# A change to a kernel

A Trainium2 kernel in raw Bass. Each change is traced through the code before it is run; then its result is given, and at the end why.

## The inputs

From the reference program:

~~~python
D_MODEL = 2048
BATCH = 1
SEQ = 256
DEPTH = 1
CTX_LEN = 256
GRID_W = 64
ATTN_HEADS = 8
ATTN_HEAD_DIM = 64
ATTN_VALUE_DIM = 2 * ATTN_HEAD_DIM
ATTN_WIDTH = ATTN_HEADS * ATTN_VALUE_DIM
QK_WIDTH = 2 * ATTN_HEADS * ATTN_HEAD_DIM
ROPE_THETA = 10000.0
Q_BLOCK = 128
POOL_WINDOWS = (2, 4, 8, 16)
POOL_GROUPS = len(POOL_WINDOWS)
POOL_WIDTH = D_MODEL // 2
POOL_GROUP_DIM = POOL_WIDTH // POOL_GROUPS
N_BRANCHES = 2
D_FF = 4 * D_MODEL
EPS = 1e-6
Q_OFF = 0
K_OFF = Q_OFF + QK_WIDTH
V_OFF = K_OFF + QK_WIDTH
P_OFF = V_OFF + ATTN_WIDTH
G_OFF = P_OFF + POOL_WIDTH
IN_WIDTH = G_OFF + N_BRANCHES * D_MODEL
DEPTH_2 = 2
N_MIXERS = 3
HEAD_DIM = 64
ROPE_DIM = HEAD_DIM // 4
ROPE_THETA_2 = 500000.0
NORM_EPS = 1e-5
A_HEADS = D_MODEL // HEAD_DIM
A_KV_HEADS = A_HEADS // 8
A_GROUP = A_HEADS // A_KV_HEADS
A_WIDTH = A_HEADS * HEAD_DIM
A_KV_WIDTH = A_KV_HEADS * HEAD_DIM
A_IN = 2 * A_WIDTH + 2 * A_KV_WIDTH
A_WINDOW = 128
A_QBLOCK = 128
B_HEADS = D_MODEL // HEAD_DIM
def setup_inputs(seed=0):
    out = dict(first_inputs(seed))
    for name, value in second_inputs(seed + 1).items():
        if name != "x":
            out[name + "_2"] = value
    return out
def setup_inputs(seed=0):
    import zlib
    import numpy as np
    out = dict(_drawn_inputs(seed))
    spreads = {}
    factors = {'q_norm_w': 4.414,
     'k_norm_w': 3.638,
     'lambda_q1': 8.0,
     'lambda_q2': 3.935,
     'norm_w_2': 8.0,
     'final_norm_w_2': 2.784,
     'a_sinks_2': 8.0,
     'b_cmp_k_pos_2': 8.0,
     'b_cmp_k_w1_2': 3.632,
     'b_cmp_k_w2_2': 3.637,
     'b_cmp_v_pos_2': 6.603}
    for name, (base, spread) in spreads.items():
        noise = np.random.default_rng([zlib.crc32(name.encode()), seed]).standard_normal(out[name].shape)
        drawn = base * np.exp(spread * noise) if base else spread * noise
        out[name] = __import__('jax').numpy.asarray(drawn.astype(out[name].dtype))
    for name, factor in factors.items():
        out[name] = (out[name] * factor).astype(out[name].dtype)
    return out
~~~

## The kernel

This version passes the check below. Parts that the changes do not touch are left out, as marked.

~~~python
from contextlib import ExitStack
import concourse.bass as bass
import concourse.mybir as mybir
import numpy as np
F32, F32R, I32 = mybir.dt.float32, mybir.dt.float32r, mybir.dt.int32
ACT = mybir.ActivationFunctionType
ALU = mybir.AluOpType
AX = mybir.AxisListType
P = 128
D = 2048
KT = D // P
NW = 512
UK = 4
L = 256
T = L // P
# ... lines 16 to 19 left out
HD = 64
# ... lines 21 to 29 left out
UNIT, GROUP = {}, {}
# ... lines 31 to 39 left out
FRONT_PRODUCTS = [(b, rows) for b, (name, _) in enumerate(FRONT) for rows in range(2 if name in "kv" else 1)]
# ... lines 41 to 64 left out
BUILD = {}
_b = 0
for _name, _nb in BUILDS:
    BUILD[_name] = _b
# ... lines 69 to 83 left out
def plus(base, step, i):
    return base if i is None else base + step * i
def dit_kernel(nc, a, out):
    ctx = ExitStack()
    sb = lambda n, s, d=F32: ctx.enter_context(nc.sbuf_tensor(n, s, d))
    sem = lambda n: ctx.enter_context(nc.semaphore(n))
    v3 = lambda ap, n: ap.rearrange("p (t n) -> p t n", n=n)
    raw = sb("raw", [P, 4, UK, NW])
    whi = sb("whi", [P, 2, UK, NW], F32R)
    wlo = sb("wlo", [P, 2, UK, NW], F32R)
    xhi = sb("xhi", [P, KT, L], F32R)
    xlo = sb("xlo", [P, KT, L], F32R)
    with nc.sbuf_tensor("hhi", [P, 8, L], F32R) as hhi, nc.sbuf_tensor("hlo", [P, 8, L], F32R) as hlo:
        pass
    qkv = sb("qkv", [P, 10240])
    with nc.sbuf_tensor("front", [P, 8192], F32), nc.sbuf_tensor("ghi", [P, KT, L], F32R) as ghi, \
            nc.sbuf_tensor("glo", [P, KT, L], F32R) as glo:
        pass
    with nc.sbuf_tensor("front2", [P, 12288], F32), nc.sbuf_tensor("chi", [P, 4, L], F32R) as chi, \
            nc.sbuf_tensor("clo", [P, 4, L], F32R) as clo:
        pass
    arena = sb("arena", [P, 16384])
    res, rows, big = arena[:, 0:4096], arena[:, 4096:8192], arena[:, 8192:16384]
# ... lines 107 to 143 left out
    band = rows[:, 2048:4096].rearrange("p (s g n) -> p s g n", s=2, g=4)
# ... lines 145 to 147 left out
    prob = v3(rows[:, 0:1024], NW)
    probT = rows[:, 1792:2304]
    slab2 = v3(rows[:, 3072:3840], P)
    slab = v3(rows[:, 1024:1792], P)
    slabT = rows[:, 2304:3072]
    orow, osq = v3(rows[:, 3840:4096], VD), sb("osq", [P, VD])[:, :]
# ... lines 154 to 157 left out
    mix_tile = lambda kt: 2 * (kt // 4) + kt % 2 + 8 * (kt % 4 // 2)
    ga_b, gm_b = qkv[:, 4096:6144], qkv[:, 6144:8192]
    gate_sum = (qkv[:, 8192:8704], qkv[:, 8832:9344])
    hid = v3(rows[:, 0:2048], W1)
# ... lines 162 to 180 left out
    ATTN["a"].update(
        qT=queries_of(qT_a), kT=(kT_a, kT_a), gate=qkv[:, 6144:7168], half=4 * [qkv[:, 7168:8192]], norm=qkv[:, 9216:9472],
        norm_w=qkv[:, 7168:7424].rearrange("p (t n) -> p t n", t=T),
        prob=[rows[:, 1040 * n:1040 * (n + 1)] for n in range(2)], probT=(rows[:, 2080:3104], qkv[:, 8192:9216]),
        o=8 * [rows[:, 3104:3616]], v=lambda g, u, k: kv_a[:, k, 256 + g * HD:256 + (g + 1) * HD],
        masks=(causal[:, 0:P], windowed))
    half_b = [big[:, 3072:4096]] + [qT_b[:, 1024 * n:1024 * (n + 1)] for n in range(3)]
    ATTN["b"].update(
        qT=queries_of(qT_b), kT=(kTs, kTw), gate=qkv[:, 9216:10240], half=half_b, norm=tab[:, 384:640],
        norm_w=z2[:, 0, 0:256].rearrange("p (t n) -> p t n", t=T),
        prob=[rows[:, 1024 * n:1024 * (n + 1)] for n in range(2)], probT=(rows[:, 2048:3072], rows[:, 3072:4096]),
# ... lines 192 to 196 left out
    w1c = v3(rows, 256)
# ... lines 198 to 205 left out
    acc = ctx.enter_context(nc.psum_tensor("acc", [P, 4, NW], F32))
# ... lines 207 to 211 left out
    hi_ready, lo_ready = sem("hi_ready"), sem("lo_ready")
# ... lines 213 to 215 left out
    hi_rounded, xt_ready = sem("hi_rounded"), sem("xt_ready")
# ... lines 217 to 253 left out
    def front_destination(p):
        b, rows = FRONT_PRODUCTS[p % 12]
        name, j = FRONT[b]
        return front_out[name, rows][:, :, j * NW:(j + 1) * NW]
    def front_done(eng, p):
        (quarter, n) = divmod(p, 12)
        b, rows = FRONT_PRODUCTS[n]
        if FRONT[b][0] in "kv" and rows == 0:
# ... lines 262 to 265 left out
    def chained(eng, signal):
        count = [0, 0]
        def link(ins, i=None):
            count[0] += 1
            ins.then_inc(signal, 1)
            eng.wait_ge(signal, plus(count[0], count[1], i))
        def looped(per, turns):
            count[1] = per
            start = count[0]
            def end():
                assert count[0] - start == per, (count[0] - start, per)
                count[0], count[1] = start + per * turns, 0
# ... lines 278 to 281 left out
    def _(sp):
        count = {"load": 0, "plain": 0, "mod": 0, "sum": 0}
        def load(kind, src, narrow=False):
# ... lines 285 to 287 left out
            if n >= 4:
                before = LOADS[0:n - 3]
                if before[-1] == "plain":
                    sp.wait_ge(lo_ready, 2 * before.count("plain"))
# ... lines 292 to 357 left out
        for t, half, through, n in ((0, 0, final_act, 1), (0, 1, final_act, 2), (1, 0, final_dve, 1), (1, 1, final_act, 3)):
            cols = slice(half * W1, (half + 1) * W1)
# ... lines 360 to 363 left out
    def _(pool):
# ... lines 365 to 385 left out
        def root_of_output(n, i=None):
            pool.wait_ge(mean_ready, plus(n + 1, 3, i))
            pool.tensor_tensor(rstd_o, mean_o, neghalf[:, 0:1], ALU.pow).then_inc(rstd_ready, 1)
        def root(n, width, i=None, per=0, first=0):
            pool.wait_ge(mean_ready, plus(n + 1, per, i))
            at = slice(first, first + width)
            pool.tensor_tensor(rstd[:, at], mean[:, at], neghalf[:, 0:width], ALU.pow).then_inc(rstd_ready, 1)
        root(RMS["rows"], 2)
# ... lines 394 to 398 left out
        pool.wait_ge(turned, BUILD["mix"])
# ... lines 400 to 417 left out
        for t in range(T):
            root(RMS["mlp"] + t, 1, first=t)
        pool.wait_ge(xt_ready, BUILD["hidden"])
# ... lines 421 to 452 left out
    def _(act):
# ... lines 454 to 456 left out
        def split_halves(first, n, i=None, per=0, loads=0):
            loads = loads or per
            for k, half in ((h // 2, h % 2) for h in range(first, first + n)):
                if k < UNITS:
                    n = LOAD_OF_UNIT[k]
                    if half == 0:
                        act.wait_ge(raw_in[n % 4], plus(16 * (n // 4 + 1), 4 * loads, i))
                    if k >= 2:
                        act.wait_ge(units_used, plus(2 * k - 3 + half, 2 * per, i))
                    on = slice(half * UK // 2, (half + 1) * UK // 2)
                    act.activation(whi[:, k % 2, on], raw[:, n % 4, on], ACT.Copy).then_inc(hi_ready, 1)
        def split(u, n, i=None, per=0, loads=0):
            split_halves(2 * u, 2 * n, i, per, loads)
        def group_done(last, i=None, per=0):
            act.wait_ge(units_used, plus(2 * last + 2, 2 * per, i))
        def banks(g):
            return acc[:, 2 * (g % 2):2 * (g % 2) + 2, :]
        def build(g, k, dst, scale=None, shift=None, i=None, per=0):
            bank = turn[:, g % 2, :]
            act.wait_ge(turned, plus(g + 1, per, i))
            out2 = dst[:, k:k + 2, :].rearrange("p k n -> p (k n)")
            if scale is None:
                act.activation(out2, bank, ACT.Copy).then_inc(hi_rounded, 1)
            elif shift is None:
                for n in range(2):
                    ins = act.activation(dst[:, k + n, :], bank[:, n * L:(n + 1) * L], ACT.Copy, scale=scale(k + n))
                ins.then_inc(hi_rounded, 1)
            else:
                if g % 8 >= 2:
                    act.wait_ge(xt_ready, g - 1)
# ... lines 487 to 490 left out
                act.activation(out2, mtmp[:, g % 2, :], ACT.Copy).then_inc(hi_rounded, 1)
# ... lines 492 to 512 left out
        def front_build(n):
            quarter, rows, pair = n // 4, n // 2 % 2, n % 2
            scale, shift = ((scale_x, shift_x), (scale_ctx, shift_ctx))[rows]
            dst = (xhi[:, 4 * quarter + 2 * pair:4 * quarter + 2 * pair + 2, :], chi[:, 2 * pair:2 * pair + 2, :])[rows]
            act.wait_ge(turned, n + 1)
            act.wait_ge(cond_ready, quarter + 1)
            if n >= 2:
                act.wait_ge(xt_ready, n - 1)
            if rows:
                act.wait_ge(units_used, 16 * quarter)
            for c in range(2):
                kt = 4 * quarter + 2 * pair + c
                ins = act.activation(mtmp[:, n % 2, c * L:(c + 1) * L], turn[:, n % 2, c * L:(c + 1) * L], ACT.Identity,
                                     scale=scale[:, kt:kt + 1], bias=shift[:, kt:kt + 1])
            link(ins)
            act.activation(dst.rearrange("p k n -> p (k n)"), mtmp[:, n % 2, :], ACT.Copy).then_inc(hi_rounded, 1)
# ... lines 529 to 572 left out
        u0, g0 = UNIT["att"], GROUP["att"]
        def copy_pool(g):
            act.wait_ge(y_done, g + 1)
            for d in range(2):
                ins = act.activation(dT[:, 2 * g + d, :], acc[:, 3, d * L:(d + 1) * L], ACT.Copy,
# ... lines 578 to 590 left out
        for h in range(HEADS1):
            act.wait_ge(slab_turned, 1 + (h + 1))
            act.activation(slabT, aux_flat[:, 0:768], ACT.Copy).then_inc(slabT_ready, 1)
            def exponentials(t):
                act.wait_ge(max1, plus(t + 1, T, h))
# ... lines 596 to 599 left out
            def copy_probs(t):
                act.wait_ge(attn_turned, plus(t + 1, T, h))
                act.activation(probT, aux[:, 0, :], ACT.Copy).then_inc(attnT_ready, 1)
            def copy_output(t):
                act.wait_ge(head_out, plus(t + 1, T, h))
                act.activation(orow[:, t, :], acc[:, 2, 0:VD], ACT.Copy).then_inc(head_sq, 1)
# ... lines 606 to 628 left out
        def build_mix(i):
            for g in (2 * i, 2 * i + 1):
                build(BUILD["mix"] + g, mix_tile(2 * g), ghi, lambda k: 0.5)
        u0 = UNIT["up"]
# ... lines 633 to 637 left out
        def squares(n, group, junk, tiles=range(T)):
            cols = slice(n * NW, (n + 1) * NW)
            for t in tiles:
                if len(tiles) == 1 and t == 0:
                    act.wait_ge(first_rows_added, 1 if group < GROUP["mlp"] else 2)
# ... lines 643 to 646 left out
        def build_rows(g, t, k, dst):
            act.wait_ge(turned, BUILD["mlp"] + g + 1)
            if g >= 2:
                act.wait_ge(xt_ready, BUILD["mlp"] + g - 1)
# ... lines 651 to 655 left out
            act.activation(dst[:, k:k + 4, t * P:(t + 1) * P], v3(mtmp[:, g % 2, :], P), ACT.Copy).then_inc(hi_rounded, 1)
# ... lines 657 to 663 left out
        u0 = 2 * UNIT["mlp"]
# ... lines 665 to 673 left out
        for g in range(4, 8):
            build(BUILD["mlp"] + g, 2 * g, xhi, lambda k: scale_x[:, k:k + 1], lambda k: shift_x[:, k:k + 1])
            if g < 6:
                split_halves(u0 + g, 1)
        def quarter(e, u0, b0, loads=16):
# ... lines 679 to 681 left out
            def hidden(g):
                build(b0 + g, 2 * g, hhi, i=e, per=4)
# ... lines 684 to 693 left out
            for n in range(4):
                split(u0 + 10 + 2 * n, 1, e, 16, loads)
                if e is None and n:
                    for g in (2 * n - 2, 2 * n - 1):
                        build(BUILD["a"] + g, 2 * g, xhi, norm_a)
                split(u0 + 11 + 2 * n, 1, e, 16, loads)
            if e is not None:
# ... lines 701 to 710 left out
        with act.Fori(0, 4) as e:
            quarter(e, UNIT["mlp"], BUILD["hidden"], loads=20)
        with act.Fori(0, 3) as e:
            quarter(e, UNIT["mlp"] + 4 * 16, BUILD["hidden"] + 4 * 4)
        quarter(None, UNIT["mlp"] + 7 * 16, BUILD["hidden"] + 7 * 4)
# ... lines 716 to 721 left out
        u0 = UNIT["a_in"]
        for g in range(5):
            if g == 0:
                split(u0 + 2, 1)
                for n in (6, 7):
                    build(BUILD["a"] + n, 2 * n, xhi, norm_a)
# ... lines 728 to 741 left out
        def attention(name):
# ... lines 743 to 766 left out
            def gate_tanhs(g):
                act.wait_ge(acc_freed, GROUP[at["z"]] + g + 1)
                act.wait_ge(taken, r0 + 2 * g)
                act.activation(at["gate"], at["half"][g], ACT.Tanh).then_inc(gate_tanh, 1)
# ... lines 771 to 796 left out
        for i in range(3, 16):
            split(UNIT["a_out"] + i + 2, 1)
            for g in NEXT_ROWS.get(i, ()):
                build(BUILD["b"] + g, 2 * g, xhi, norm_b)
        u0, g0 = UNIT["b_att"], GROUP["b_att"]
        for n in range(4):
            if n == 0:
                split(u0 + 2, 1)
                for g in (6, 7):
                    build(BUILD["b"] + g, 2 * g, xhi, norm_b)
# ... lines 807 to 813 left out
            if n < 3:
                scaled(kv6[:, :, n * NW:(n + 1) * NW], banks(g0 + n), ACT.Copy, norm).then_inc(acc_freed, 1)
            else:
                act.activation(gT, banks(g0 + 3)[:, 0, 0:L], ACT.Copy).then_inc(gT_ready, 1)
# ... lines 818 to 846 left out
        for u in range(16):
            split(u0 + 13 + u + 2, 1)
            if u == 0:
                act.wait_ge(gates_turned, 1)
                scaled(gate_b, v3(banks(g0 + 3)[:, 1, 0:L], P)[:, :, 0:B_GATES], ACT.Sigmoid, norm).then_inc(acc_freed, 1)
            if u in STEPS:
                step(*STEPS[u])
            if u % 4 == 3:
                group_done(u0 + 13 + u)
                scaled(q2[:, :, u // 4 * NW:(u // 4 + 1) * NW], banks(g0 + u // 4), ACT.Copy, norm_q).then_inc(acc_freed, 1)
# ... lines 857 to 861 left out
        for t in range(T):
# ... lines 863 to 865 left out
            for half in range(t, 2):
                part = rows3[:, t, half * W1:(half + 1) * W1]
                act.activation(part, part, ACT.Copy, scale=rstd[:, t:t + 1]).then_inc(final_act, 1)
    @block.vector
    def _(dve):
# ... lines 871 to 873 left out
        def split_halves(first, n, i=None, per=0):
            for k, half in ((h // 2, h % 2) for h in range(first, first + n)):
                if k < UNITS:
                    on = slice(half * UK // 2, (half + 1) * UK // 2)
                    dve.wait_ge(hi_ready, plus(2 * k + 1 + half, 2 * per, i))
                    dve.tensor_tensor(wlo[:, k % 2, on], raw[:, LOAD_OF_UNIT[k] % 4, on], whi[:, k % 2, on].bitcast(F32), ALU.subtract)\
                       .then_inc(lo_ready, 1)
        def split(u, n, i=None, per=0):
            split_halves(2 * u, 2 * n, i, per)
        def group_done(last, i=None, per=0):
            dve.wait_ge(units_used, plus(2 * last + 2, 2 * per, i))
        def banks(g):
            return acc[:, 2 * (g % 2):2 * (g % 2) + 2, :]
        def build(g, k, hi, lo, scale=None, shift=False, i=None, per=0):
            dve.wait_ge(hi_rounded, plus(g + 1, per, i))
            bank = turn[:, g % 2, :]
            flat = lambda x: x[:, k:k + 2, :].rearrange("p k n -> p (k n)")
            if shift:
                dve.tensor_tensor(flat(lo), mtmp[:, g % 2, :], flat(hi).bitcast(F32), ALU.subtract).then_inc(xt_ready, 1)
            elif scale is None:
                dve.tensor_tensor(flat(lo), bank, flat(hi).bitcast(F32), ALU.subtract).then_inc(xt_ready, 1)
            else:
                for n in range(2):
                    ins = dve.scalar_tensor_tensor(lo[:, k + n, :], bank[:, n * L:(n + 1) * L], scale(k + n),
                                                   hi[:, k + n, :].bitcast(F32), ALU.mult, ALU.subtract)
                ins.then_inc(xt_ready, 1)
# ... lines 900 to 912 left out
        def first_norm(t0):
            dve.wait_ge(rstd_ready, t0 // T + 1)
            for i in range(t0, t0 + T):
                part = arena[:, i * D:(i + 1) * D]
                dve.tensor_scalar(part, part, rstd[:, i:i + 1], None, ALU.mult).then_inc(normed, 1)
# ... lines 918 to 935 left out
        def front_build(n):
            to = 2 * (n % 2) + (0 if n // 2 % 2 else 4 * (n // 4))
            hi, lo = (chi, clo) if n // 2 % 2 else (xhi, xlo)
            dve.wait_ge(hi_rounded, n + 1)
            flat = lambda x: x[:, to:to + 2, :].rearrange("p k n -> p (k n)")
            dve.tensor_tensor(flat(lo), mtmp[:, n % 2, :], flat(hi).bitcast(F32), ALU.subtract).then_inc(xt_ready, 1)
# ... lines 942 to 946 left out
        def tables():
# ... lines 948 to 967 left out
            for part in (6.28125, 0.0019350051879882812, 3.0199159819567e-07):
                link(dve.scalar_tensor_tensor(ang, angk, -part, ang, ALU.mult, ALU.add))
# ... lines 970 to 993 left out
        def sum_rows(total, c, k, tiles, i=None):
            n = LOAD_OF_SUM[c]
            if tiles[0] == 0:
                dve.wait_ge(raw_in[n % 4], plus(16 * (n // 4 + 1), 80, i))
            for kk in tiles:
                kt = UK * k + kk
                x = cflat[:, 2 * kt:2 * kt + 1]
                if kt == 0:
                    ins = dve.tensor_scalar(total, raw[:, n % 4, kk], x, None, ALU.mult)
                else:
                    ins = dve.scalar_tensor_tensor(total, raw[:, n % 4, kk], x, total, ALU.mult, ALU.add)
                if kk < UK - 1:
                    link(ins, i)
            if tiles[-1] == UK - 1:
                ins.then_inc(cond_summed, 1)
                dve.wait_ge(cond_summed, plus(c + 1, 4, i))
        norm_summed = 0
        def sum_for_norm(count):
            for c in range(norm_summed, norm_summed + count):
                if c >= 8 and c % 4 == 0:
                    dve.wait_ge(norm_columns, c // 4 - 1)
                sum_rows(norm_sums[c // 4], SUM["norm"] + c, c % 4, range(UK))
# ... lines 1016 to 1058 left out
        u0 = UNIT["att"]
# ... lines 1060 to 1063 left out
        def head(h, i, last=False):
            def maximum(t):
                dve.wait_ge(scores1, plus(t + 1, T, h))
                link(dve.tensor_reduce(lam[:, 0:2], turn[:, :, :], AX.X, ALU.max), i)
                dve.tensor_scalar(lam[:, 0:2], lam[:, 0:2], -(HD ** -0.5), None, ALU.mult).then_inc(max1, 1)
            def probabilities(t):
                dve.wait_ge(exp1, 1 + (plus(t + 1, T, h)))
# ... lines 1071 to 1074 left out
            def output(t):
                root = RMS["att1"] + (2 if last else 3) + t
                dve.wait_ge(head_sq, 1 + (plus(t + 1, T, h)))
# ... lines 1078 to 1080 left out
                dve.wait_ge(rstd_ready, plus(root, 3, h))
# ... lines 1082 to 1086 left out
            if not last:
                dve.wait_ge(slab_turned, 1 + plus(1, 1, h))
# ... lines 1089 to 1093 left out
            if not last:
                prepare(h + 1, i, plus(RMS["att1"] + 2, 3, h))
# ... lines 1096 to 1117 left out
        def add_condition(b):
# ... lines 1119 to 1121 left out
            part = (ga_b, gm_b)[b // 4][:, (b % 4) * NW:(b % 4 + 1) * NW]
            dve.tensor_tensor(part, aux[:, 1 if b < 4 else b % 2, :], part, ALU.add).then_inc(modcol_taken, 1)
        def build_mix(i):
            for g in (2 * i, 2 * i + 1):
                build(BUILD["mix"] + g, mix_tile(2 * g), ghi, glo, lambda k: 0.5)
        def split_and_sum(u, c):
            for half in range(2):
                sum_rows(gate_sum[c // 4 % 2], SUM["gates"] + c, c % 4, (2 * half, 2 * half + 1))
                split_halves(2 * u + half, 1)
        for i in range(4):
# ... lines 1132 to 1134 left out
            def gated_sum(n, dst):
                for t in range(T):
                    ins = dve.scalar_tensor_tensor(dst[:, t, :], gates[:, t, ga[n]], 1.0, acc[:, 2 * n + t, :], ALU.add, ALU.mult)
# ... lines 1138 to 1180 left out
        def norm_rows(t, n):
            part = slice(n * NW, (n + 1) * NW)
            dve.wait_ge(rstd_ready, RMS["mlp"] + t + 1)
            dve.tensor_scalar(rows3[:, t, part], res3[:, t, part], rstd[:, t:t + 1], None, ALU.mult).then_inc(normed, 1)
        def build_rows(g, t, k):
            tok = slice(t * P, (t + 1) * P)
            dve.wait_ge(hi_rounded, BUILD["mlp"] + g + 1)
            dve.tensor_tensor(xlo[:, k:k + 4, tok], v3(mtmp[:, g % 2, :], P), xhi[:, k:k + 4, tok].bitcast(F32), ALU.subtract)\
               .then_inc(xt_ready, 1)
# ... lines 1190 to 1194 left out
        split_halves(2 * UNIT["mlp"], 1)
# ... lines 1196 to 1200 left out
        split_halves(2 * UNIT["mlp"] + 1, 1)
        mean_of_blocks(1, 4 + 4 * T, EPS1)
        split_halves(2 * UNIT["mlp"] + 2, 1)
# ... lines 1204 to 1206 left out
        split_halves(2 * UNIT["mlp"] + 3, 1)
# ... lines 1208 to 1211 left out
        for g in range(4, 8):
            build(BUILD["mlp"] + g, 2 * g, xhi, xlo, shift=True)
            if g < 6:
                split_halves(2 * UNIT["mlp"] + g, 1)
        norm_a = lambda k: cols2[:, V_NORM_A + k:V_NORM_A + k + 1]
        norm_b = lambda k: cols2[:, V_NORM_B + k:V_NORM_B + k + 1]
        def quarter(e, u0, g0, b0, s0, last=False, conditions=False):
            def split_with_condition(u, k):
                for half in range(2):
                    split_halves(2 * u + half, 1, e, 16)
                    if conditions:
                        sum_rows(cond_sum[:, bass.ds(e * NW, NW)], SUM["mlp"] + k, k, (2 * half, 2 * half + 1), e)
            def square(n):
                dve.wait_ge(acc_freed, plus(g0 + n + 1, 6, e))
                part = hid[:, :, n * NW:(n + 1) * NW]
                dve.tensor_tensor(part, part, part, ALU.mult).then_inc(squared, 1)
            def hidden(g):
                build(b0 + g, 2 * g, hhi, hlo, i=e, per=4)
# ... lines 1230 to 1247 left out
            for n in range(4):
# ... lines 1249 to 1252 left out
                if last and n:
                    for g in (2 * n - 2, 2 * n - 1):
                        build(BUILD["a"] + g, 2 * g, xhi, xlo, norm_a)
# ... lines 1256 to 1258 left out
                part = yacc[:, :, cols]
                if n == 0:
                    dve.wait_ge(zeroed, 1)
                dve.tensor_tensor(part, banks(n), part, ALU.add).then_inc(acc_freed, 1)
                if last:
                    dve.wait_ge(modcol_taken, 1 + CONDITIONS1 + 8)
                    dve.wait_ge(acc_freed, g0 + 2 + n + 1)
                    link(dve.tensor_tensor(part, part, bc(gm_b[:, cols].unsqueeze(1), [P, T, NW]), ALU.mult))
                    dve.tensor_tensor(res3[:, :, cols], res3[:, :, cols], part, ALU.add).then_inc(res_done, 1)
# ... lines 1268 to 1276 left out
        with dve.Fori(0, 4) as e:
            end = looped(12, 4)
            quarter(e, UNIT["mlp"], GROUP["mlp"], BUILD["hidden"], 0, conditions=True)
            end()
        with dve.Fori(0, 3) as e:
            quarter(e, UNIT["mlp"] + 4 * 16, GROUP["mlp"] + 4 * 6, BUILD["hidden"] + 4 * 4, 8)
        quarter(None, UNIT["mlp"] + 7 * 16, GROUP["mlp"] + 7 * 6, BUILD["hidden"] + 7 * 4, 14, last=True)
        split(UNIT["a_in"] + 2, 1)
        for g in (6, 7):
            build(BUILD["a"] + g, 2 * g, xhi, xlo, norm_a)
# ... lines 1287 to 1319 left out
        def attention(name):
# ... lines 1321 to 1325 left out
            def half_gate(g):
                group_done(UNIT[at["z"]] + 4 * g + 3)
                dve.wait_ge(norm_copied, z0 // KVG + 1)
                dve.tensor_tensor(v3(at["half"][g], L), acc[:, 2:4, :].rearrange("p b (c n) -> p (b c) n", c=2),
                                  bc(at["norm"].unsqueeze(1), [P, 4, L]), ALU.mult).then_inc(acc_freed, 1)
            def gate(g):
                dve.wait_ge(gate_tanh, z0 + g + 1)
                link(dve.scalar_tensor_tensor(at["gate"], at["gate"], 1.0, at["half"][g], ALU.add, ALU.mult))
            def maxima(q):
# ... lines 1335 to 1342 left out
                for c in range(2):
                    for u in range(2):
                        k = 2 * c + u
                        h = g * HG + 4 * i + 2 * u + c
                        dve.tensor_tensor_reduce(out=prob[:, c, u, :], in0=acc[:, c, u * keys:(u + 1) * keys], in1=at["masks"][t],
# ... lines 1348 to 1376 left out
            def outputs_low(n):
                g, t = divmod(n, T)
                tiles, tok = slice(4 * g, 4 * g + 4), slice(t * P, (t + 1) * P)
                dve.wait_ge(o_hi, r0 + n + 1)
                dve.tensor_tensor(glo[:, tiles, tok], v3(at["o"][n], P), ghi[:, tiles, tok].bitcast(F32), ALU.subtract)                   .then_inc(gated, 1)
# ... lines 1382 to 1432 left out
        def add_output(name, n, tiles=slice(0, T)):
            part = res3[:, tiles, n * NW:(n + 1) * NW]
            return dve.tensor_tensor(part, banks(GROUP[name] + n)[:, tiles], part, ALU.add)
        dve.wait_ge(masks_in, 16)
        attention("a")
        for i in range(3, 16):
            split(UNIT["a_out"] + i + 2, 1)
            for g in NEXT_ROWS.get(i, ()):
                build(BUILD["b"] + g, 2 * g, xhi, xlo, norm_b)
# ... lines 1442 to 1445 left out
        for g in (6, 7):
            build(BUILD["b"] + g, 2 * g, xhi, xlo, norm_b)
# ... lines 1448 to 1453 left out
        def step(kind, n):
            if kind == "turn" and n in ("b_kc", "b_vc"):
# ... lines 1456 to 1458 left out
                for half in range(2):
                    on = slice(half * HD, (half + 1) * HD)
                    kc = kcT[on, :].rearrange("p (g c m two) -> p two m g c", g=KVG, c=16, two=2)[:, half]
# ... lines 1462 to 1510 left out
            else:
                group_done(UNIT["b_out"] + 15)
                add_output("b_out", 3, slice(1, 2)).then_inc(acc_freed, 1)
                dve.wait_ge(acc_freed, GROUP["b_out"] + 4)
            dve.tensor_tensor(rows3[:, t, cols], res3[:, t, cols], fin_w[:, cols], ALU.mult).then_inc(weighted, 1)
            mean_of_blocks(t, 4 + 10 * T + t - 1, EPS2)
        dve.wait_ge(weighted, 2)
        dve.wait_ge(rstd_ready, RMS["final"] + 2)
        dve.tensor_scalar(rows3[:, 1, 0:W1], rows3[:, 1, 0:W1], rstd[:, 1:2], None, ALU.mult).then_inc(final_dve, 1)
    @block.tensor
    def _(pe):
# ... lines 1522 to 1541 stand in the diff
            for t in range(T):
                for k, tiles in ((2, (0, 1, 2, 3)), (3, (0, 1)), (3, (2, 3))):
                    if between is not None and (t, k, tiles[0]) == (T - 1, 3, 2):
                        between()
                    mm = multiply(u + k - 2, k, 4, bank0, 0, hi, lo, tiles=tiles, tile=tile, rows=(t,), used=t == T - 1)
                if t == 0:
                    mm.then_inc(first_rows_done, 1)
        def product(u0, g, k_units, k_first=0, hi=xhi, lo=xlo, built=None, i=None, per=0, g_count=0, g_per=0):
# ... lines 1550 to 1558 stand in the diff
            for kk in range(UK):
                kt = UK * k + kk
                mm = pe.matmul(bank[32 * kk:32 * (kk + 1), :], cflat[:, 2 * kt:2 * kt + 32], raw[:, n % 4, kk],
                               start=k == 0, stop=k == 3, tile_position=(0, 32 * kk))
            mm.then_inc(cond_used, 1)
        def front_condition(c):
            if c % 4 == 0:
                pe.wait_ge(modrow_ready, c // 4)
            condition(c, c % 4, aux[:, 0, :])
        def front_columns(m):
            pe.wait_ge(modrow_ready, m + 1)
            pe.wait_ge(modcol_taken, 1 + m)
# ... lines 1571 to 1580 left out
        def front_rows(n):
            quarter, src, pair = n // 4, (res3, rows3)[n // 2 % 2], n % 2
            if n >= 2:
                pe.wait_ge(xt_ready, n - 1)
            for k in range(2):
                for t in range(T):
                    kt = 4 * quarter + 2 * pair + k
                    mm = pe.transpose(turn[:, n % 2, k * L + t * P:k * L + (t + 1) * P], src[:, t, kt * P:(kt + 1) * P], ident[:, :])
            mm.then_inc(turned, 1)
        def turn_rows(name, src, pairs=range(8), i=None, per=0, ready=None):
            for g in pairs:
                n = (BUILD[name] if name in BUILD else name) + g
                if ready is not None:
                    ready(g)
                if n >= 2:
                    pe.wait_ge(xt_ready, plus(n - 1, per, i))
                for k in range(2):
                    for t in range(T):
                        mm = pe.transpose(turn[:, n % 2, k * L + t * P:k * L + (t + 1) * P],
# ... lines 1600 to 1612 stand in the diff
                        turn_rows(build, src, (4 + kk,), ready=ready)
        def turned_groups(name, count, build, src):
            first_group(name, build, src)
            product(UNIT[name] + 4, GROUP[name] + 1, 4, built=built(build), g_count=GROUP[name] + 1)
            groups(name, count // 2 - 1, first=2, build=build)
        def groups(name, turns, first=0, build=None):
            with pe.Fori(0, turns) as i:
                for n in range(2):
                    product(UNIT[name] + 4 * (first + n), GROUP[name] + first + n, 4, built=built(build), i=i, per=8,
                            g_count=GROUP[name] + first + n, g_per=2)
        pe.wait_ge(c_in, 48)
        pe.transpose(aux[:, 0, 0:32], c_rows, ident[0:32, 0:32]).then_inc(setup_turned, 1)
# ... lines 1625 to 1640 left out
        for p, (quarter, (b, rows)) in enumerate((q, x) for q in range(4) for x in FRONT_PRODUCTS):
# ... lines 1642 to 1644 left out
            for part in range(2):
                pe.wait_ge(xt_ready, 4 * quarter + 2 * rows + part + 1)
                hi, lo, k_first = (chi, clo, 0) if rows else (xhi, xlo, 4 * quarter)
                mm = multiply(u, 0, 1, 2 * (p % 2), k_first, hi, lo, tiles=(2 * part, 2 * part + 1), used=rows == shared)
            if shared and rows == 0:
# ... lines 1650 to 1655 left out
            if rows == 0 and (quarter, b) in SUM_COLUMNS:
                norm_column(SUM_COLUMNS[quarter, b], columns)
            if quarter < 3:
                if (b, rows) == (6, 0):
# ... lines 1660 to 1662 left out
                if rows == shared:
# ... lines 1664 to 1669 left out
            elif rows == shared and b in (3, 4):
                pe.wait_ge(pool_in, 16)
                pe.wait_ge(acc_freed, 12 * quarter + 2)
                for n in range(2 * (b - 3), 2 * (b - 3) + 2):
                    if n >= 2:
                        pe.wait_ge(pooled_copied, n - 1)
                    else:
                        pe.wait_ge(xt_ready, BUILD["mix"])
# ... lines 1678 to 1684 left out
        u0, g0 = UNIT["att"], GROUP["att"]
# ... lines 1686 to 1692 left out
        def pool_product(g):
            if g == 0:
                pe.wait_ge(pool_in, 32)
                pe.wait_ge(acc_freed, g0)
            else:
                pe.wait_ge(y_ready, g)
            for d in range(2):
                for c in range(2):
                    mm = pe.matmul(acc[:, 3, d * L:(d + 1) * L], poolw[:, g, c, d * P:(d + 1) * P], dT[:, 2 * g + c, :],
                                   start=c == 0, stop=c == 1)
            mm.then_inc(y_done, 1)
        for h in range(HEADS1):
            def fill(k):
                if k == 0:
                    pe.wait_ge(acc_freed, g0 + h - (h == 0))
                multiply(u0 + k, k, 4, 0, i=h, per=4)
            def scores(t):
                pe.wait_ge(exp1, 1 + (plus(t, T, h)))
# ... lines 1711 to 1714 left out
            def turn_probs(t):
                pe.wait_ge(attn1, plus(t + 1, T, h))
# ... lines 1717 to 1719 left out
            def output(t):
                pe.wait_ge(attnT_ready, plus(t + 1, T, h))
                pe.wait_ge(head_sq, 1 + plus(t, T, h))
                if h and t == 0:
                    pe.wait_ge(headT_ready, h)
                for k in range(4):
                    mm = pe.matmul(acc[:, 2, 0:VD], probT[:, k * P:(k + 1) * P], v1[:, k, h * VD:(h + 1) * VD],
# ... lines 1727 to 1750 left out
        u0, g0 = UNIT["up"], GROUP["up"]
# ... lines 1752 to 1756 left out
        def turn_mix(i):
            pe.wait_ge(acc_freed, GROUP["up"] + 2 * i + 2)
            turn_rows("mix", rows3, (2 * i, 2 * i + 1))
        for i in range(4):
            for k in range(4):
                if k % 2 == 0:
                    pe.wait_ge(acc_freed, g0 + 2 * i + k // 2 - 1)
                if i == 0:
                    pe.wait_ge(up_ready, 2 * k + 2)
                multiply(u0 + 4 * i + k, k % 2, 2, 2 * (k // 2), 8 * (k // 2))
                if i > 0 and k == 1:
                    turn_mix(i - 1)
                if i == 0 and k == 0:
                    turn_head(HEADS1 - 1)
                if (i, k) == (3, 0):
                    sum_rows(0)
        u0, g0 = UNIT["wo"], GROUP["wo"]
        for n in range(4):
            pe.wait_ge(acc_freed, g0 + n - 1)
            for k in range(4 if n < 3 else 2):
                if n == 0:
                    built("mix")(k)
                multiply(u0 + 4 * n + k, k, 4, 2 * ((g0 + n) % 2), 0, ghi, glo, tile=mix_tile)
                if n == 0 and k == 0:
                    turn_mix(3)
                if k == 3 and n == 0 or k == 1 and n > 1:
                    sum_rows(max(n, 1))
        def turn_tiles(g, t, k):
            pe.wait_ge(normed, 4 + 4 * t + k // 4 + 1)
            pe.wait_ge(xt_ready, BUILD["mlp"] + g - 1)
            for n in range(4):
                mm = pe.transpose(turn[:, g % 2, n * P:(n + 1) * P], rows3[:, t, (k + n) * P:(k + n + 1) * P], ident[:, :])
            mm.then_inc(turned, 1)
# ... lines 1790 to 1818 stand in the diff
            def hidden(pairs):
                turn_rows(b0, hid, pairs, i=e, per=4,
                          ready=lambda g: pe.wait_ge(squared, plus(s0 + g // 2 + 1, 2, e)))
            if first:
                first_columns()
            else:
                product(u0, 0, 4, built=built("mlp"), i=e, per=16, g_count=g0, g_per=6)
            pe.wait_ge(acc_freed, plus(g0, 6, e))
            for k in range(4):
                multiply(u0 + 4 + k, k, 4, 2, i=e, per=16)
                if last and k in (0, 3):
                    for b in (4, 5) if k == 0 else (6, 7):
                        sum_rows(b)
# ... lines 1832 to 1844 stand in the diff
                    for tiles in ((0, 1), (2, 3)):
                        multiply(u0 + 8 + 2 * n + k, k, 2, 2 * (n % 2), 0, hhi, hlo, e, 16, tiles=tiles)
                        if last and k == 1 and tiles[0] == 0:
                            turn_rows("a", res3, (2 * n - 2, 2 * n - 1), ready=lambda g: pe.wait_ge(res_done, g // 2 + 1))
        quarter(None, u0, g0, BUILD["hidden"], 0, first=True)
        with pe.Fori(1, 7) as e:
            quarter(e, u0, g0, BUILD["hidden"], 0)
        quarter(None, u0 + 7 * 16, g0 + 7 * 6, BUILD["hidden"] + 7 * 4, 14, last=True)
        def turn_blocks(name, src):
            pe.wait_ge(flat_copied, FLAT[name])
            for n in range(8):
                mm = pe.transpose(turn_flat[:, n * P:(n + 1) * P], src(n), ident[:, :])
            mm.then_inc(flat_turned, 1)
        def turn_keys(name, n):
            pe.wait_ge(dup_ready, n)
            turn_blocks(name, lambda n: kdup[:, n % T, n // T, :])
        def turn_queries(layer, g):
            pe.wait_ge(q_roped, ATTN[layer]["group0"] + g + 1)
            turn_blocks(f"{layer}_q{g}", lambda n: q2[:, n // 4, g * NW + n % 4 * P:g * NW + (n % 4 + 1) * P])
        def turn_norm(n, at):
            pe.wait_ge(norm_set, n + 1)
            for t in range(T):
                mm = pe.matmul(aux[:, 1, t * P:(t + 1) * P], at["norm_w"][:, t, :], ident[:, :], start=True, stop=True)
            mm.then_inc(norm_turned, 1)
        u0, g0 = UNIT["a_in"], GROUP["a_in"]
# ... lines 1870 to 1879 stand in the diff
                    turn_norm(0, ATTN["a"])
                if g >= 2 and k == 2:
                    turn_queries("a", g - 2)
        def multiply_gate(u, k, tiles):
            for kk in tiles:
                if kk % 2 == 0:
                    pe.wait_ge(hi_ready, 2 * u + 1 + kk // 2)
                kt = UK * k + kk
                w_hi, w_lo = whi[:, u % 2, kk], wlo[:, u % 2, kk]
                for w, x in ((w_hi, xhi), (w_hi, xlo), (w_lo, xhi)):
                    if w is w_lo and kk % 2 == 0:
                        pe.wait_ge(lo_ready, 2 * u + 1 + kk // 2)
                    for c in range(4):
                        mm = pe.matmul(acc[:, 2 + c // 2, c % 2 * L:(c % 2 + 1) * L], w[:, c * P:(c + 1) * P], x[:, kt, :],
                                       start=kt == 0 and c % 2 == 0 and w is w_hi and x is xhi,
                                       stop=kt == KT - 1 and w is w_lo, skip_group_check=True)
                if kk % 2 == 1:
                    mm.then_inc(units_used, 1)
        def multiply_out(name, i, tiles=range(UK)):
            n, k = OUT_ORDER[i]
            multiply(UNIT[name] + i, k, 4, 2 * ((GROUP[name] + n) % 2), 0, ghi, glo, tiles=tiles)
        def attention(name):
# ... lines 1902 to 1904 left out
            def fill(half):
                u, part = divmod(half, 2)
                tiles = (0, 1) if part == 0 else (2, 3)
                if u < 16:
                    if u % 4 == 0 and part == 0:
                        pe.wait_ge(acc_freed, GROUP[at["z"]] + u // 4 - (u == 0))
                    multiply_gate(UNIT[at["z"]] + u, u % 4, tiles)
                else:
                    if u == 16 and part == 0:
                        pe.wait_ge(acc_freed, GROUP[at["out"]])
                    pe.wait_ge(gated, r0 + 2 * (u - 16) + 2)
                    multiply_out(at["out"], u - 16, tiles)
            def scores(q):
# ... lines 1918 to 1924 left out
                for u in range(2):
                    j = 2 * i + u if name == "a" else i
                    for c in range(2):
                        on = slice(c * HD, (c + 1) * HD)
                        mm = pe.matmul(acc[:, c, u * keys:(u + 1) * keys], at["qT"][on, g, t, j, :],
# ... lines 1930 to 1943 left out
            def outputs(q):
# ... lines 1945 to 1953 left out
                for k in range(t + 1):
                    for u in range(2 if name == "b" else 1):
# ... lines 1956 to 1959 left out
                        for c in range(2):
                            mm = pe.matmul(aux[c * HD:(c + 1) * HD, n % 2, to:to + w], at["v"](g, u, k),
                                           pT[:, 512 * c + o:512 * c + o + w], start=i == k == u == 0, stop=k == t,
                                           tile_position=(0, c * HD), skip_group_check=True)
# ... lines 1964 to 1976 left out
            def compressed_outputs(n):
                pe.wait_ge(cmp_pT_ready, n + 1)
                pe.wait_ge(v_wide_ready, n // T + 1)
                for j in range(4):
                    mm = pe.matmul(aux[:, n % 2, j * P:(j + 1) * P], v_wide[:, j * P:(j + 1) * P], cmp_pT, start=False, stop=True,
                                   skip_group_check=True)
# ... lines 1983 to 1996 left out
            for q in range(ns):
# ... lines 1998 to 2001 left out
                for half in range(at["halves"]):
                    fill(4 + at["halves"] * q + half)
# ... lines 2004 to 2020 left out
                pe.wait_ge(gated, ATTN[name[0]]["round0"] + ROUNDS)
            if k == 0 and n >= 2:
                pe.wait_ge(acc_freed, GROUP[name] + n - 1)
            multiply_out(name, i)
        attention("a")
        through = lambda g: pe.wait_ge(acc_freed, GROUP["a_out"] + g // 2 + 1)
        for i in range(3, 16):
            output("a_out", i)
            if i in NEXT_ROWS:
                turn_rows("b", res3, NEXT_ROWS[i], ready=through)
        u0, g1 = UNIT["b_att"], GROUP["b_att"]
# ... lines 2032 to 2041 stand in the diff
        gates_bank = 2 * ((g0 + 3) % 2)
        u = u0 + 12
        for kt in range(KT):
            if kt % 8 == 0:
                pe.wait_ge(lo_ready, 2 * u + 1 + kt // 8)
            cols = slice(kt % 4 * P, (kt % 4 + 1) * P)
            for n, (w, x) in enumerate(((whi, xhi), (wlo, xhi), (whi, xlo))):
                mm = pe.matmul(acc[:, gates_bank, 0:L], w[:, u % 2, kt // 4, cols], x[:, kt, :], start=kt == 0 and n == 0,
                               stop=kt == KT - 1 and n == 2, skip_group_check=True)
            if kt % 8 == 7:
                mm.then_inc(units_used, 1)
# ... lines 2053 to 2086 left out
        pe.wait_ge(xt_ready, BUILD["b"] + 8)
        pe.wait_ge(zeroed, 3)
        for u in range(16):
            if u % 4 == 0:
                pe.wait_ge(acc_freed, g0 + 4 + u // 4 - 1)
            multiply(u0 + 13 + u, u % 4, 4, 2 * ((g0 + u // 4) % 2))
            if u == 0:
                pe.wait_ge(gT_ready, 1)
                for t in range(T):
                    mm = pe.transpose(acc[:, gates_bank + 1, t * P:(t + 1) * P], gT[:, t * P:(t + 1) * P], ident[:, :])
# ... lines 2097 to 2104 left out
def shape_constants():
# ... lines 2106 to 2111 left out
    for g, w in enumerate((2, 4, 8, 16)):
        for t in range(L):
            lo, hi = max(t - w // 2, 0), min(t + w - w // 2, L)
            band[lo:hi, g, t] = 1.0 / (hi - lo)
            band[t, g, t] -= 1
    band = band.reshape(T, P, 4, L).transpose(1, 0, 2, 3)
    half = HD // 2
    inv = (f(10000.0) ** (-np.arange(0, half, 2, dtype=f) / f(half))).astype(f)
    tok = np.arange(L)
    cos, sin = np.ones((6, P, HD), f), np.zeros((6, P, HD), f)
    for n, pos in enumerate((tok // 64, tok % 64)):
        ang = pos.astype(f)[:, None] * inv[None, :]
        c, s = np.cos(ang).reshape(T, P, 16), np.sin(ang).reshape(T, P, 16)
        for tiles in (slice(0, 2), slice(2, 4)):
            cos[tiles, :, n * 32:n * 32 + 16] = cos[tiles, :, n * 32 + 16:n * 32 + 32] = c
            sin[tiles, :, n * 32:n * 32 + 16], sin[tiles, :, n * 32 + 16:n * 32 + 32] = -s, s
# ... lines 2128 to 2168 left out
~~~

## The check

Each version is built for the chip and then run in the instruction-level simulator with its race detector on. The run must end, and the outputs must be finite and agree with the reference within bounds. A version can fail by a data race, a semaphore race, a deadlock, NaN or inf, wrong values, a read of memory that it has not written, or a refusal by the build. The simulator fills memory that was never written with NaN and refuses most reads of bytes that still belong to an earlier tile.

## Change 1, to the kernel above

~~~diff
--- before.py
+++ after.py
@@ -1522,20 +1522,28 @@
         for signal, n in ((modcol_ready, 1), (slab_turned, 1)):
             pe.sem_inc(signal, n)
         def multiply(u, k, k_units, bank0, k_first=0, hi=xhi, lo=xlo, i=None, per=0, tiles=range(UK), used=True, tile=lambda kt: kt,
-                     rows=range(T)):
-            for kk in tiles:
-                if kk % 2 == 0:
-                    pe.wait_ge(hi_ready, plus(2 * u + 1 + kk // 2, 2 * per, i))
-                kt = k_first + UK * k + kk
-                w_hi, w_lo = whi[:, u % 2, kk], wlo[:, u % 2, kk]
-                for x, w in ((hi, w_hi), (lo, w_hi), (hi, w_lo)):
-                    if w is w_lo and kk % 2 == 0:
-                        pe.wait_ge(lo_ready, plus(2 * u + 1 + kk // 2, 2 * per, i))
-                    for t in rows:
-                        mm = pe.matmul(acc[:, bank0 + t, :], x[:, tile(kt), t * P:(t + 1) * P], w,
-                                       start=kt == k_first and x is hi and w is w_hi,
-                                       stop=kt == k_first + UK * k_units - 1 and w is w_lo, skip_group_check=True)
-                if kk % 2 == 1 and used:
+                     rows=range(T), rounded=None):
+            for half in range(2):
+                pair = [kk for kk in tiles if kk // 2 == half]
+                if not pair:
+                    continue
+                if pair[0] % 2 == 0:
+                    pe.wait_ge(hi_ready, plus(2 * u + 1 + half, 2 * per, i))
+                if rounded is not None:
+                    pe.wait_ge(hi_rounded, rounded)
+                for x, w in ((hi, whi), (lo, whi), (hi, wlo)):
+                    if w is wlo and pair[0] % 2 == 0:
+                        pe.wait_ge(lo_ready, plus(2 * u + 1 + half, 2 * per, i))
+                    if x is lo and rounded is not None:
+                        pe.wait_ge(xt_ready, rounded)
+                        rounded = None
+                    for kk in pair:
+                        kt = k_first + UK * k + kk
+                        for t in rows:
+                            mm = pe.matmul(acc[:, bank0 + t, :], x[:, tile(kt), t * P:(t + 1) * P], w[:, u % 2, kk],
+                                           start=kt == k_first and x is hi and w is whi,
+                                           stop=kt == k_first + UK * k_units - 1 and w is wlo, skip_group_check=True)
+                if pair[-1] % 2 == 1 and used:
                     mm.then_inc(units_used, 1)
             return mm
         def last_units(u, bank0, hi, lo, tile=lambda kt: kt, between=None):
@@ -1550,9 +1558,7 @@
             if g_count >= 2:
                 pe.wait_ge(acc_freed, plus(g_count - 1, g_per, i))
             for k in range(k_units):
-                if built is not None:
-                    built(k)
-                multiply(u0 + k, k, k_units, 2 * (g % 2), k_first, hi, lo, i, per)
+                multiply(u0 + k, k, k_units, 2 * (g % 2), k_first, hi, lo, i, per, rounded=None if built is None else built(k))
         def condition(c, k, bank):
             n = LOAD_OF_COND[c]
             pe.wait_ge(raw_in[n % 4], 16 * (n // 4 + 1))
@@ -1600,13 +1606,13 @@
                                           src[:, t, (2 * g + k) * P:(2 * g + k + 1) * P], ident[:, :])
                 mm.then_inc(turned, 1)
         def built(name, i=None, per=0):
-            return lambda k: pe.wait_ge(xt_ready, plus(BUILD[name] + 2 * k + 2, per, i))
+            return lambda k: plus(BUILD[name] + 2 * k + 2, per, i)
         def first_group(name, build, src, hi=xhi, lo=xlo, ready=None):
             g = GROUP[name]
             turn_rows(build, src, range(4), ready=ready)
             pe.wait_ge(acc_freed, g - 1)
             for k in range(4):
-                built(build)(k)
+                pe.wait_ge(xt_ready, built(build)(k))
                 for kk in range(UK):
                     multiply(UNIT[name] + k, k, 4, 2 * (g % 2), 0, hi, lo, tiles=(kk,))
                     if k == 0:
@@ -1790,29 +1796,25 @@
         last_units(u0 + 14, 2 * ((g0 + 3) % 2), ghi, glo, mix_tile, between=lambda: turn_tiles(0, 0, 0))
         u0, g0 = UNIT["mlp"], GROUP["mlp"]
         def first_columns():
-            def part(t, k, tiles):
-                multiply(u0 + k, k, 4, 2 * (g0 % 2), tiles=tiles, rows=(t,), used=t == 1)
+            def part(t, k, tiles, rounded=None):
+                multiply(u0 + k, k, 4, 2 * (g0 % 2), tiles=tiles, rows=(t,), used=t == 1, rounded=rounded)
             def turn_pair(g):
                 turn_rows("mlp", rows3, (g,), ready=lambda g: pe.wait_ge(normed, 8 + g // 2 + 1))
             turn_tiles(1, 0, 4)
             pe.wait_ge(acc_freed, g0 - 1)
-            pe.wait_ge(xt_ready, BUILD["mlp"] + 1)
-            part(0, 0, range(UK))
+            part(0, 0, range(UK), BUILD["mlp"] + 1)
             turn_tiles(2, 1, 0)
-            pe.wait_ge(xt_ready, BUILD["mlp"] + 2)
-            part(0, 1, (0, 1))
+            part(0, 1, (0, 1), BUILD["mlp"] + 2)
             turn_tiles(3, 1, 4)
             part(0, 1, (2, 3))
             for k in range(2):
-                pe.wait_ge(xt_ready, BUILD["mlp"] + 3 + k)
                 for n in range(2):
-                    part(1, k, (2 * n, 2 * n + 1))
+                    part(1, k, (2 * n, 2 * n + 1), BUILD["mlp"] + 3 + k if n == 0 else None)
                     if (k, n) != (1, 0):
                         turn_pair(4 + k + n)
             for k in (2, 3):
-                built("mlp")(k)
                 for n in range(2):
-                    multiply(u0 + k, k, 4, 2 * (g0 % 2), tiles=(2 * n, 2 * n + 1))
+                    multiply(u0 + k, k, 4, 2 * (g0 % 2), tiles=(2 * n, 2 * n + 1), rounded=built("mlp")(k) if n == 0 else None)
                     if (k, n) == (2, 0):
                         turn_pair(7)
         def quarter(e, u0, g0, b0, s0, first=False, last=False):
@@ -1832,13 +1834,11 @@
                 if k in (1, 2):
                     hidden((k - 1,))
             pe.wait_ge(acc_freed, plus(g0 + 1, 6, e))
-            pe.wait_ge(xt_ready, plus(b0 + 2, 4, e))
             for tiles in ((0, 1, 2), (3,)):
-                multiply(u0 + 8, 0, 2, 0, 0, hhi, hlo, e, 16, tiles=tiles)
+                multiply(u0 + 8, 0, 2, 0, 0, hhi, hlo, e, 16, tiles=tiles, rounded=plus(b0 + 2, 4, e) if tiles[0] == 0 else None)
                 if tiles[0] == 0:
                     hidden((2, 3))
-            pe.wait_ge(xt_ready, plus(b0 + 4, 4, e))
-            multiply(u0 + 9, 1, 2, 0, 0, hhi, hlo, e, 16)
+            multiply(u0 + 9, 1, 2, 0, 0, hhi, hlo, e, 16, rounded=plus(b0 + 4, 4, e))
             for n in range(1, 4):
                 pe.wait_ge(acc_freed, plus(g0 + 1 + n, 6, e))
                 for k in range(2):
@@ -1870,10 +1870,8 @@
         for g in range(5):
             pe.wait_ge(acc_freed, g0 + g - 1)
             for k in range(4):
-                if g == 0:
-                    built("a")(k)
-                multiply(u0 + 4 * g + k, k, 4, 2 * (g % 2))
-                if g == 0 and k == 0:
+                multiply(u0 + 4 * g + k, k, 4, 2 * (g % 2), rounded=built("a")(k) if g == 0 else None)
+                if g == 0 and k == 1:
                     turn_rows("a", res3, (6, 7), ready=lambda g: pe.wait_ge(res_done, 4))
                 if g == 1 and k == 2:
                     turn_keys("a_k", 1)
@@ -2032,10 +2030,8 @@
         for n in range(3):
             pe.wait_ge(acc_freed, g1 + n - 1)
             for k in range(4):
-                if n == 0:
-                    built("b")(k)
-                multiply(u0 + 4 * n + k, k, 4, 2 * ((g1 + n) % 2))
-                if n == 0 and k == 0:
+                multiply(u0 + 4 * n + k, k, 4, 2 * ((g1 + n) % 2), rounded=built("b")(k) if n == 0 else None)
+                if n == 0 and k == 1:
                     turn_rows("b", res3, (6, 7), ready=through)
         g0 = g1
         pe.wait_ge(acc_freed, g0 + 2)
~~~

### Trace

1. The diff, hunk by hunk.
   - `multiply`: adds the argument `rounded`. Each half unit is walked as three operand passes over a pair of tiles, with waits on `hi_rounded` and `xt_ready`. It touches `acc`, `whi`, `wlo`, `units_used`.
   - `product`: passes `built(k)` as `rounded`.
   - `built`: its lambda now returns a number and no longer issues `pe.wait_ge(xt_ready, ...)`.
   - `first_group`: wraps that number in an explicit wait.
   - `first_columns`: waits become `rounded` values BUILD["mlp"]+1, +2, +3, +4, +6, +8.
   - `quarter`: the waits b0+2 and b0+4 (step 4 per trip) become `rounded`.
   - `a_in` and `b_att` first groups: `rounded`, and the turning of pairs 6 and 7 moves from after k=0 to after k=1.

2. Do the counts of `units_used` and the start/stop flags survive?
   - Full range: pairs [0,1] and [2,3], two increments, as before.
   - `tiles=(0,1,2)`: pair [0,1] increments. Pair [2] waits for half 1 and does not increment, because `pair[-1] % 2` is 0. The later `(3,)` skips the wait and increments.
   - Single tiles in `first_group`: kk=0 waits, kk=1 increments, kk=2 waits, kk=3 increments.
   - `start` is set only for kt == k_first with hi and whi. That is the first matmul into each bank, and `acc[:, bank0 + t]` puts each t in its own bank, so one start cannot clear the other's bits. `stop` sits on the last tile's wlo pass, which is issued last.
   The arithmetic is the same sum in another order, so this closes.

3. Is `hi_rounded` in step with `xt_ready`? ACT increments it once for each build, in `build`, `build_rows` and `front_build`. DVE waits `hi_rounded` at g+1 before the matching `xt_ready` increment, so the indices agree. In `multiply` the lo pass waits `xt_ready` at the same number before reading lo. `rounded = None` then skips the wait in the second half, whose tiles are in the same unit and already covered. Unit k holds tiles 4k..4k+3, from builds 2k and 2k+1, hence BUILD+2k+2: 2, 4, 6, 8.

4. `first_columns`: `part(0,0)` needs build 0 (t=0, tiles 0-3), value +1. `part(0,1)` needs build 1, +2. `part(1,0)` and `part(1,1)` need +3 and +4. k=2 and k=3 need +6 and +8. In `quarter`, unit u0+8 reads hhi tiles 0-3 at b0+2 and unit u0+9 reads tiles 4-7 at b0+4. In trip e=3 these are b0+14 and b0+16, from per=4. All are covered.

5. Can the moved turn lock up `a_in`?
   - PE at k=1 needs unit u0+1. ACT splits it in the last quarter: n=3 gives `split(u0 + 11 + 2 * n)`, which is mlp unit 17 of that quarter, that is a_in unit 1.
   - ACT then runs `split(u0 + 2, 1)`, which needs only unit 0 used, and `build` 6, 7, which need `turned`. PE issues those turns after k=1.
   - k=2 needs BUILD+6 and unit 2; k=3 needs BUILD+8, after the turns.
   For `b_att`, the loop to i=15 splits a_out+17, which is b_att unit 1, before the same sequence. No cycle in either place.

6. `built` changed its meaning, so every caller matters. `product` and `first_group` are adapted, and so are `first_columns`, `a_in` and `b_att`. One printed bare call lies outside every hunk, in the `wo` group:
   `if n == 0:` / `built("mix")(k)` / `multiply(u0 + 4 * n + k, k, 4, 2 * ((g0 + n) % 2), 0, ghi, glo, tile=mix_tile)`.
   It now computes BUILD["mix"]+2k+2 and throws it away. No `rounded` is passed. The four waits for +2, +4, +6 and +8 are gone.

7. Do other waits cover ghi and glo? `mix_tile` gives 0, 1, 8, 9 for kt 0-3, and build g writes `mix_tile(2 * g)` and the next tile, so unit k needs builds 2k and 2k+1.
   - k=0: in the `up` loop at i=3, `turn_mix(2)` turns groups 4 and 5. The turn of 5 waits `xt_ready` at BUILD+4, so builds 0-3 are done. Unit 0 is safe.
   - After k=0, `turn_mix(3)` turns 6 and 7, and the turn of 7 waits BUILD+6. Builds 0-5 are done, so k=1 and k=2 are safe.
   - k=3 reads tiles `mix_tile(12..15)` = 6, 7, 14, 15 from builds 6 and 7. The old wait at BUILD+8 was the direct one.

8. Could the weight semaphores close k=3 indirectly? PE waits `hi_ready` at 2u+1 for unit wo+3. If ACT runs `build_mix(3)` before splitting that unit, this covers ghi. The lo pass of half 0 comes next: it reads glo tiles 6 and 7 with `w is whi`, ahead of the `lo_ready` wait for that half. DVE writes glo in build 6, and ACT's `split_halves` waits only for `raw_in` and `units_used`, never for DVE's build. Only `lo_ready` of unit wo+2, waited at k=2, could cover it, and only if DVE runs `build_mix(3)` before that split. The DVE and ACT order here is in lines left out. The printed places of the same shape (`a_in`, and ACT's part of `b_att`) split unit u0+2 first and build 6, 7 after it. No printed line orders glo tiles 6 and 7 before their read.

9. Would the turn itself help? PE increments `turned` for 6 and 7 and goes on. ACT must then copy and DVE must subtract. The Trainium skill's architecture page says engines run in parallel and meet only through semaphores, so PE's own order says nothing about DVE's write. The first later `xt_ready` wait with a higher target, in `turn_tiles(0, 0, 0)`, asks BUILD["mlp"]-1, and it comes after the whole `wo` group has been multiplied.

10. Weighing. The reordering, the new waits and the moved turns hold up. The discarded value at `built("mix")(k)` removes the ordering between DVE's write of glo tiles 6 and 7 (build 6) and PE's read in wo unit 3. The detector would report that as an unordered write and read in SBUF before any value comparison. The remaining doubt is the unseen DVE order around `build_mix(3)`, which could supply the edge. The forecast is a data race.

Verdict before the run: it fails with a data race (chance of passing: 17 in 100).

### Result

The version failed with a data race.

~~~text
RaceCondition: Single-core race (core 0)
READ(glo) without proper synchronization with prior op WRITE(glo) which is DVE instruction #715, but this READ is only synchronized with DVE instructions through #714.
Prior Instruction I-4974 : DVE TensorScalarPtr wait:S[hi_rounded]>=23 out=[dt.float32r@glo_set+1536:[[4096, 128], [1, 256]]] in=[dt.float32@turn_set:[[1024, 128], [1, 256]], 0.5, dt.float32@ghi_set+1536:[[4096, 128], [1, 256]]] op0=AluOpType.mult reverse0=False op1=AluOpType.subtract reverse1=False apply_transpose=False is_tensor_scalar_addr=False is_scalar_tensor_tensor=True is_tensor_tensor_scan=False negate_second_output=False 
Current Instruction I-11147 :  PE Matmult out=[dt.float32@acc_set:[[2048, 128], [1, 512]]] in=[dt.float32r@whi_set+2048:[[4096, 128], [1, 512]], dt.float32r@glo_set+1536:[[4096, 128], [1, 128]]] start_tensor_calc=False stop_tensor_calc=False tile_size=(128, 128) tile_position=(0, 0) 
~~~

## Trying a fix

Step 6 found the discarded `built("mix")(k)`, and step 7 its reach. The message's write is build 6: `hi_rounded` 23 makes BUILD["mix"] 16, and `glo` offset 1536 is tile 6. The `wo` unit 3 read needs `xt_ready` at 24. An explicit wait, as in `first_group`, supplies it.

~~~diff
--- before.py
+++ after.py
@@ -1782,5 +1782,5 @@
             for k in range(4 if n < 3 else 2):
                 if n == 0:
-                    built("mix")(k)
+                    pe.wait_ge(xt_ready, built("mix")(k))
                 multiply(u0 + 4 * n + k, k, 4, 2 * ((g0 + n) % 2), 0, ghi, glo, tile=mix_tile)
                 if n == 0 and k == 0:
~~~

The patched line puts the four original waits, 18, 20, 22 and 24, back at their original places in the `wo` group, so DVE's writes of `glo` come before PE's reads and no new cycle can arise there. Every other printed caller of `built` uses its number. The remaining risk is a fault in a later group, such as the moved turns in `a_in` and `b_att`, that this race hid; the trace found their orders sound, so passing is likely. Chance of passing: 91 in 100.

The patched version passed the check.

The run confirms that the wait at `built("mix")(k)` removes the race and that the check finds no second fault behind it; the patched version was not run on a chip. The patch cures the fault. It leaves the waits of the first `wo` group as they were before the change: the `hi` pass there still waits for DVE's low halves. Passing the number as `rounded` there would let the `hi` pass wait for `hi_rounded` alone; no run tested this.

## Why change 1 failed

A lambda that only returns a number orders nothing; the order comes from the wait that uses the number. Before the change the `wo` line was itself that wait, and it protected every `glo` read of the group's first product. The increment of `xt_ready` follows DVE's `glo` write, so waiting for it is a cure. The Trainium skill's overview calls unsynced access to shared memory a real hazard, so a chip may read stale `glo` (not run).

The trace in hindsight. The forecast was right, by the right cause. Steps 6 to 8 decided it. One statement in step 9 is false: the wait in `turn_tiles(0, 0, 0)` "comes after the whole `wo` group has been multiplied". It is passed as `between` to `last_units`, which calls it before tiles 2 and 3 of the last unit for row 1; that is still long after wo unit 3. Step 8 left the DVE order around `build_mix(3)` open, in left-out lines. The message settles it: PE's edge stops one instruction before the write of tile 6. The patched version bears this out, since restoring the wait was enough to pass.

To carry over. When a helper that issued a wait is changed to return the wait's value, find every caller outside the diff and check that each result is used. For a bare call left behind, check whether other waits cover every read that the lost wait ordered.
